# Expert gate and up weights packed into one DRAM tensor and loaded with one DMA per expert, with the ring slots reassigned

A Trainium2 kernel in raw Bass, reviewed for correctness before it was run.

## The reference

~~~python
import math
import jax, jax.numpy as jnp
from jax import lax
import numpy as np
D_MODEL = 1024
BATCH = 1
SEQ = 128
DEPTH = 1
DEC_BATCH = 1
DEC_SEQ = 128
PAST_LEN = 128
GRID_W = 64
D_S5 = 768
S5_H = 16
N_S5_GROUPS = D_S5 // S5_H
S5_STATE = 64
D_FNET = D_MODEL - D_S5
N_FNET_GROUPS = 4
FNET_GW = D_FNET // N_FNET_GROUPS
N_EXPERTS = 32
TOP_K = 4
D_FF = D_MODEL
SWIGLU_LIMIT = 7.0
SWIGLU_ALPHA = 1.702
RMS_EPS = 1e-6
DT_MIN = 1e-3
DT_MAX = 1e-1
POS_TEMP = 10000.0
kernel_name = 'hymba_s5_fnet_moe_diffusion_step'
def rms_norm(x, g):
    xf = x.astype(jnp.float32)
    y = xf * lax.rsqrt(jnp.mean(xf * xf, axis=-1, keepdims=True) + RMS_EPS)
    return (y * g.astype(jnp.float32)).astype(x.dtype)
def grid_pos_embed(n_tokens, dim, dtype):
    rows = n_tokens // GRID_W
    t = jnp.arange(rows * GRID_W)
    r = (t // GRID_W).astype(jnp.float32)
    col = (t % GRID_W).astype(jnp.float32)
    q = dim // 4
    omega = 1.0 / POS_TEMP ** (jnp.arange(q, dtype=jnp.float32) / q)
    def emb(p):
        a = p[:, None] * omega[None, :]
        return jnp.concatenate([jnp.sin(a), jnp.cos(a)], axis=-1)
    return jnp.concatenate([emb(r), emb(col)], axis=-1).astype(dtype)
def cmul(ar, ai, br, bi):
    return ar * br - ai * bi, ar * bi + ai * br
def scan_combine(e1, e2):
    a1r, a1i, b1r, b1i = e1
    a2r, a2i, b2r, b2i = e2
    ar, ai = cmul(a2r, a2i, a1r, a1i)
    br, bi = cmul(a2r, a2i, b1r, b1i)
    return ar, ai, br + b2r, bi + b2i
def s5_mixer(u, init_re, init_im, lam_re, lam_im, log_dt, b_re, b_im, c_re, c_im, d_skip, w_glu):
    bsz, L, _ = u.shape
    uf = u.astype(jnp.float32)
    ug = uf.reshape(bsz, L, N_S5_GROUPS, S5_H)
    y = d_skip.astype(jnp.float32) * uf
    finals_re = []
    finals_im = []
    for d in range(2):
        reverse = d == 1
        dt = jnp.exp(log_dt[d].astype(jnp.float32))[:, None]
        a_re = jnp.minimum(lam_re[d].astype(jnp.float32), -1e-4)
        a_im = lam_im[d].astype(jnp.float32)
        mag = jnp.exp(a_re * dt)
        ab_re = mag * jnp.cos(a_im * dt)
        ab_im = mag * jnp.sin(a_im * dt)
        den = a_re * a_re + a_im * a_im
        nr = ab_re - 1.0
        f_re = (nr * a_re + ab_im * a_im) / den
        f_im = (ab_im * a_re - nr * a_im) / den
        bb_re, bb_im = cmul(f_re[..., None], f_im[..., None],
                            b_re[d].astype(jnp.float32), b_im[d].astype(jnp.float32))
        bu_re = jnp.einsum('blgh,gph->blgp', ug, bb_re)
        bu_im = jnp.einsum('blgh,gph->blgp', ug, bb_im)
        s0r, s0i = cmul(ab_re, ab_im, init_re[:, d].astype(jnp.float32), init_im[:, d].astype(jnp.float32))
        first = L - 1 if reverse else 0
        last = 0 if reverse else L - 1
        bu_re = bu_re.at[:, first].add(s0r)
        bu_im = bu_im.at[:, first].add(s0i)
        a_br = jnp.broadcast_to(ab_re, bu_re.shape)
        a_bi = jnp.broadcast_to(ab_im, bu_im.shape)
        _, _, s_re, s_im = lax.associative_scan(scan_combine, (a_br, a_bi, bu_re, bu_im),
                                                reverse=reverse, axis=1)
        finals_re.append(s_re[:, last])
        finals_im.append(s_im[:, last])
        yd = (jnp.einsum('blgp,ghp->blgh', s_re, c_re[d].astype(jnp.float32))
              - jnp.einsum('blgp,ghp->blgh', s_im, c_im[d].astype(jnp.float32)))
        y = y + yd.reshape(bsz, L, D_S5)
    z = jax.nn.gelu(y)
    out = z * jax.nn.sigmoid(z @ w_glu.astype(jnp.float32))
    return out.astype(u.dtype), jnp.stack(finals_re, axis=1), jnp.stack(finals_im, axis=1)
def fourier_mixer(u, w_fnet):
    bsz, L, _ = u.shape
    ug = u.astype(jnp.float32).reshape(bsz, L, N_FNET_GROUPS, FNET_GW)
    f = jnp.fft.fft2(ug, axes=(1, 3), norm='ortho').real
    out = jnp.einsum('blgc,gce->blge', f, w_fnet.astype(jnp.float32)).reshape(bsz, L, D_FNET)
    return out.astype(u.dtype)
def moe(h, w_router, b_router, w_gate, b_gate, w_up, b_up, w_down, b_down):
    bsz, L, D = h.shape
    t = h.reshape(bsz * L, D)
    logits = t.astype(jnp.float32) @ w_router.astype(jnp.float32) + b_router.astype(jnp.float32)
    top_v, top_i = lax.top_k(logits, TOP_K)
    top_w = jax.nn.softmax(top_v, axis=-1)
    comb = jnp.sum(jax.nn.one_hot(top_i, N_EXPERTS, dtype=jnp.float32) * top_w[..., None], axis=1)
    comb = comb.astype(h.dtype)
    gate = jnp.einsum('td,edf->tef', t, w_gate) + b_gate
    up = jnp.einsum('td,edf->tef', t, w_up) + b_up
    gate = jnp.minimum(gate, SWIGLU_LIMIT)
    up = jnp.clip(up, -SWIGLU_LIMIT, SWIGLU_LIMIT)
    act = (up + 1.0) * gate * jax.nn.sigmoid(SWIGLU_ALPHA * gate) * comb[..., None]
    out = jnp.einsum('tef,efd->td', act, w_down) + comb @ b_down
    return out.reshape(bsz, L, D)
def trunk_layer(x, mod, s_init_re, s_init_im, p):
    shift1, scale1, gate1, shift2, scale2, gate2 = jnp.split(mod, 6, axis=-1)
    h = rms_norm(x, p['norm1_g']) * (1.0 + scale1) + shift1
    proj = h @ p['w_in']
    u_s5 = proj[..., :D_S5]
    u_f = proj[..., D_S5:]
    y_s5, fin_re, fin_im = s5_mixer(u_s5, s_init_re, s_init_im, p['lam_re'], p['lam_im'], p['log_dt'],
                                    p['b_re'], p['b_im'], p['c_re'], p['c_im'], p['d_skip'], p['w_glu'])
    y_f = fourier_mixer(u_f, p['w_fnet'])
    x = x + gate1 * (jnp.concatenate([y_s5, y_f], axis=-1) @ p['w_out'])
    h2 = rms_norm(x, p['norm2_g']) * (1.0 + scale2) + shift2
    x = x + gate2 * moe(h2, p['w_router'], p['b_router'], p['w_gate'], p['b_gate'],
                        p['w_up'], p['b_up'], p['w_down'], p['b_down'])
    return x, fin_re, fin_im
def setup_inputs(seed: int = 0) -> dict:
    key = jax.random.key(seed)
    ks = jax.random.split(key, 32)
    f32 = jnp.float32
    def nrm(k, shape, scale):
        return scale * jax.random.normal(k, shape, f32)
    G, P, H, E, D = N_S5_GROUPS, S5_STATE, S5_H, N_EXPERTS, D_MODEL
    lam_im = jnp.broadcast_to(jnp.pi * jnp.arange(P, dtype=f32), (DEPTH, 2, G, P)) + nrm(ks[7], (DEPTH, 2, G, P), 0.01)
    return {
        'x_prompt': nrm(ks[0], (BATCH, SEQ, D), 1.0),
        'x_sample': nrm(ks[1], (DEC_BATCH, DEC_SEQ, D), 1.0),
        'c': nrm(ks[2], (DEC_BATCH, D), 1.0),
        'state_s5_re': nrm(ks[3], (DEC_BATCH, DEPTH, 2, G, P), 0.3),
        'state_s5_im': nrm(ks[4], (DEC_BATCH, DEPTH, 2, G, P), 0.3),
        'c_ctx': nrm(ks[5], (D,), 1.0),
        'w_ada': nrm(ks[6], (DEPTH, D, 6 * D), D ** -0.5),
        'b_ada': nrm(ks[8], (DEPTH, 6 * D), 0.01),
        'norm1_g': 1.0 + nrm(ks[9], (DEPTH, D), 0.02),
        'w_in': nrm(ks[10], (DEPTH, D, D), D ** -0.5),
        's5_lam_re': -0.5 + nrm(ks[11], (DEPTH, 2, G, P), 0.01),
        's5_lam_im': lam_im,
        's5_log_dt': jax.random.uniform(ks[12], (DEPTH, 2, G), f32, math.log(DT_MIN), math.log(DT_MAX)),
        's5_b_re': nrm(ks[13], (DEPTH, 2, G, P, H), (2 * H) ** -0.5),
        's5_b_im': nrm(ks[14], (DEPTH, 2, G, P, H), (2 * H) ** -0.5),
        's5_c_re': nrm(ks[15], (DEPTH, 2, G, H, P), (2 * P) ** -0.5),
        's5_c_im': nrm(ks[16], (DEPTH, 2, G, H, P), (2 * P) ** -0.5),
        's5_d': nrm(ks[17], (DEPTH, D_S5), 1.0),
        's5_w_glu': nrm(ks[18], (DEPTH, D_S5, D_S5), D_S5 ** -0.5),
        'w_fnet': nrm(ks[19], (DEPTH, N_FNET_GROUPS, FNET_GW, FNET_GW), FNET_GW ** -0.5),
        'w_out': nrm(ks[20], (DEPTH, D, D), D ** -0.5),
        'norm2_g': 1.0 + nrm(ks[21], (DEPTH, D), 0.02),
        'w_router': nrm(ks[22], (DEPTH, D, E), D ** -0.5),
        'b_router': nrm(ks[23], (DEPTH, E), 0.01),
        'w_gate': nrm(ks[24], (DEPTH, E, D, D_FF), D ** -0.5),
        'b_gate': nrm(ks[25], (DEPTH, E, D_FF), 0.01),
        'w_up': nrm(ks[26], (DEPTH, E, D, D_FF), D ** -0.5),
        'b_up': nrm(ks[27], (DEPTH, E, D_FF), 0.01),
        'w_down': nrm(ks[28], (DEPTH, E, D_FF, D), D_FF ** -0.5),
        'b_down': nrm(ks[29], (DEPTH, E, D), 0.01),
        'norm_f_g': 1.0 + nrm(ks[30], (D,), 0.02),
    }
def reference(x_prompt, x_sample, c, state_s5_re, state_s5_im, c_ctx,
              w_ada, b_ada, norm1_g, w_in, s5_lam_re, s5_lam_im, s5_log_dt,
              s5_b_re, s5_b_im, s5_c_re, s5_c_im, s5_d, s5_w_glu, w_fnet, w_out,
              norm2_g, w_router, b_router, w_gate, b_gate, w_up, b_up, w_down, b_down,
              norm_f_g):
    n_prompt = x_prompt.shape[0]
    n_lat = x_sample.shape[1]
    ctx = x_prompt
    lat = x_sample + grid_pos_embed(n_lat, D_MODEL, x_sample.dtype)[None]
    zero_state = jnp.zeros((n_prompt, 2, N_S5_GROUPS, S5_STATE), jnp.float32)
    new_re = []
    new_im = []
    for l in range(DEPTH):
        p = {
            'norm1_g': norm1_g[l], 'w_in': w_in[l],
            'lam_re': s5_lam_re[l], 'lam_im': s5_lam_im[l], 'log_dt': s5_log_dt[l],
            'b_re': s5_b_re[l], 'b_im': s5_b_im[l], 'c_re': s5_c_re[l], 'c_im': s5_c_im[l],
            'd_skip': s5_d[l], 'w_glu': s5_w_glu[l], 'w_fnet': w_fnet[l], 'w_out': w_out[l],
            'norm2_g': norm2_g[l], 'w_router': w_router[l], 'b_router': b_router[l],
            'w_gate': w_gate[l], 'b_gate': b_gate[l], 'w_up': w_up[l], 'b_up': b_up[l],
            'w_down': w_down[l], 'b_down': b_down[l],
        }
        mod_ctx = (jax.nn.silu(c_ctx) @ w_ada[l] + b_ada[l])[None, None, :]
        mod_lat = (jax.nn.silu(c) @ w_ada[l] + b_ada[l])[:, None, :]
        ctx, fin_re, fin_im = trunk_layer(ctx, mod_ctx, zero_state, zero_state, p)
        new_re.append(fin_re)
        new_im.append(fin_im)
        lat, _, _ = trunk_layer(lat, mod_lat, state_s5_re[:, l], state_s5_im[:, l], p)
    y_prompt = rms_norm(ctx, norm_f_g)
    y_sample = rms_norm(lat, norm_f_g)
    new_state_s5_re = jnp.stack(new_re, axis=1)
    new_state_s5_im = jnp.stack(new_im, axis=1)
    return (y_prompt, y_sample, new_state_s5_re, new_state_s5_im)
_drawn_inputs = setup_inputs
def setup_inputs(seed=0):
    import zlib
    import numpy as np
    out = dict(_drawn_inputs(seed))
    spreads = {}
    factors = {'s5_lam_re': 3.835,
     'b_router': 3.139,
     'b_gate': 8.0,
     'b_up': 8.0,
     'b_down': 8.0,
     'norm_f_g': 2.764}
    for name, (base, spread) in spreads.items():
        noise = np.random.default_rng([zlib.crc32(name.encode()), seed]).standard_normal(out[name].shape)
        drawn = base * np.exp(spread * noise) if base else spread * noise
        out[name] = __import__('jax').numpy.asarray(drawn.astype(out[name].dtype))
    for name, factor in factors.items():
        out[name] = (out[name] * factor).astype(out[name].dtype)
    return out
~~~

## The kernel before

This version passed the check below.

Parts that the change does not touch are left out, as marked.

~~~python
import math
from contextlib import ExitStack
import numpy as np
import concourse.bass as bass
from concourse import mybir
F32 = mybir.dt.float32
BF16 = mybir.dt.bfloat16
I32 = mybir.dt.int32
ALU = mybir.AluOpType
ACT = mybir.ActivationFunctionType
AX = mybir.AxisListType
P = 128
D = 1024
L = 128
KD = D // P
CH = 4
NC = L // CH
G = 48
NP = G // 2
HS = 16
ST = 64
DS5 = G * HS
NCT = DS5 // P
TC = 2 * NC
NE = 32
SL_ = 32
NR = NE + 4 * 2 * L // SL_
NRT = NR + 1
HALF = 512
QU = D // 4
MODW = 256
EPS = 1e-6
TWO_PI = 2.0 * math.pi
# ... lines 34 to 36 left out
ROUND_MAGIC = 1.5 * 2.0 ** 23
NSLOT = 12
SCRATCH = 1024
_C = {}
# ... lines 41 to 45 left out
CW = _w
def constant_tile(w_fnet):
# ... lines 48 to 65 left out
    ca = 2 * np.pi * np.outer(np.arange(64), np.arange(64)) / 64
    put("ccbd", np.kron(np.eye(2), np.cos(ca)))
    put("nscbd", -np.kron(np.eye(2), np.sin(ca)))
    put("iota", np.tile(np.arange(256.0), (P, 1)))
    put("eye", np.tile(np.eye(NE), (4, 1)))
    wf = np.zeros((P, 2, P), np.float32)
    for g in range(4):
        o = 64 * (g % 2)
        wf[o:o + 64, g // 2, o:o + 64] = w_fnet[0, g]
    put("wfbd", wf.reshape(P, 2 * P))
    return t
def position_table():
    t = np.arange(L)
    q = D // 4
    omega = (np.float32(1.0) / np.float32(10000.0) ** (np.arange(q, dtype=np.float32) / np.float32(q))).astype(np.float32)
    def emb(p):
        a = p.astype(np.float32)[:, None] * omega[None]
        return np.concatenate([np.sin(a), np.cos(a)], -1)
    lat = np.concatenate([emb(t // 64), emb(t % 64)], -1).astype(np.float32)
    return token_rows(np.zeros((L, D), np.float32), lat)
def token_rows(ctx, lat):
    a = np.stack([ctx, lat]).reshape(2, NC, 2, 2, D)
    return a.transpose(3, 0, 1, 2, 4).reshape(P, 2 * D)
def channel_rows(w):
    return w.reshape(3, 8, 2, HS, -1).transpose(0, 2, 1, 3, 4).reshape(DS5, -1)
def by_partition(w, tiles):
    return w.reshape(tiles, P, -1).transpose(1, 0, 2).reshape(P, -1)
def laid_out(x):
    dp = lambda a: a[0, 0].transpose(0, 2, 1).reshape(P, G) if a.ndim == 5 else a[0].transpose(0, 2, 1).reshape(P, G)
    log_dt = np.repeat(x['s5_log_dt'][0][:, None, :], ST, axis=1).reshape(P, G)
    cond = np.stack([x['c_ctx'], x['c'][0]]).reshape(2, KD, P).transpose(2, 0, 1).reshape(P, 2 * KD)
    params = np.concatenate([dp(x['s5_lam_re']), dp(x['s5_lam_im']), dp(x['state_s5_re']), dp(x['state_s5_im']),
                             log_dt, cond], axis=1)
    b = np.stack([x['s5_b_re'][0], x['s5_b_im'][0]])
    bt = b.transpose(1, 3, 0, 2, 4).reshape(P, 2 * G * HS)
    c = np.stack([x['s5_c_re'][0], x['s5_c_im'][0]])
    ct = c.transpose(1, 4, 0, 2, 3).reshape(P, 2 * G * HS)
    rows = np.concatenate([x['b_ada'][0].reshape(6, 4, MODW), x['norm1_g'][0].reshape(1, 4, MODW),
                           x['norm2_g'][0].reshape(1, 4, MODW)]).transpose(1, 0, 2).reshape(4, 8 * MODW)
    skip = np.zeros((2, HS, NP, HS), np.float32)
    for h in range(HS):
        skip[:, h, :, h] = x['s5_d'][0].reshape(NP, 2, HS)[:, :, h].T
    w_ada = x['w_ada'][0].reshape(2, 4, P, 6, D).transpose(3, 0, 2, 1, 4).reshape(6, 2, P, 4 * D)
    w_glu = channel_rows(channel_rows(x['s5_w_glu'][0]).T).T
    w_out = np.concatenate([channel_rows(x['w_out'][0][:DS5]), x['w_out'][0][DS5:]])
    biases = np.concatenate([x['b_gate'][0], x['b_up'][0], x['b_down'][0]], axis=1)
    down = x['w_down'].reshape(1, NE, 4, P, 2, D).transpose(0, 1, 3, 2, 4, 5).reshape(1, NE, D, D)
    return [("constants", constant_tile(x['w_fnet'])), ("positions", position_table()),
            ("tokens", token_rows(x['x_prompt'][0], x['x_sample'][0])), ("params", params), ("b", bt), ("c", ct),
            ("rows", rows), ("skip", skip.reshape(2, HS, NP * HS)), ("w_ada", w_ada), ("w_in5", by_partition(x['w_in'][0][:, :DS5], KD)),
            ("w_inf", by_partition(x['w_in'][0][:, DS5:], KD)),
            ("w_glu", by_partition(w_glu, NCT)), ("w_out", by_partition(w_out, KD)),
            ("biases", np.tile(biases, (3, 1))), ("w_router", by_partition(x['w_router'][0], KD)),
            ("b_router", x['b_router']), ("w_gate", x['w_gate']), ("w_up", x['w_up']), ("w_down", down),
            ("norm_f_g", x['norm_f_g'])]
def build(nc, cst_d, pos_d, x_d, params_d, b_d, c_d, rows_d, skip_d, w_ada, w_in5, w_inf, w_glu, w_out, biases, w_router,
          b_router, w_gate, w_up, w_down, norm_f_g, y_prompt, y_sample, new_re, new_im):
    ctx = ExitStack()
    with ctx:
        BASE = 128 + SCRATCH
        SLOT = 4 * D * 4
        RING = BASE
        A_OFF = RING + 3 * SLOT
        B_OFF = A_OFF + 25344
        C_OFF = B_OFF + 24576
        W_OFF = C_OFF + 24576
        D_OFF = W_OFF + 18432
        U_OFF = D_OFF + 30720
        X_OFF = RING + 11 * SLOT
        HT_OFF = X_OFF + 8192
        F_OFF = RING + NSLOT * SLOT
        def at(name, off, shape, dt=F32):
            n = int(np.prod(shape[1:])) * (2 if dt == BF16 else 4)
            assert off + n <= 229344, name
            return nc.alloc_sbuf_tensor_at(name, shape, dt, offset=off)
        ring = [at(f"ring{i}", RING + i * SLOT, [P, 4, D]) for i in range(NSLOT)]
        HOME = (((9, 10), (5, 6), (3, 4)), ((7, 8), (1, 2), (11, 0)))
        pairs = {a: at(f"pair{a}", RING + a * SLOT, [P, KD, D]) for a in (1, 3, 5, 7, 9)}
        spare = at("spare", D_OFF, [P, 4, D])
        gm = at("gm", A_OFF, [P, 2, G, CH, HS])
        SL = at("SL", A_OFF, [P, NC + 1, 2, 2 * G])
        prod = at("prod", B_OFF, [P, G, CH, HS])
        pos = at("pos", B_OFF + 12288, [P, 2, D])
        h_tok = at("h_tok", B_OFF + 12288, [P, 2, D])
        uc = at("uc", B_OFF + 12288, [64, G, CH, HS])
        KK = at("KK", B_OFF, [P, 5, NP, HS])
        ufT = at("ufT", B_OFF + 7680, [P, 2, 2, L])
        Zs = at("Zs", B_OFF + 9728, [P, 2, 2, 256])
        braw = at("braw", B_OFF, [96, 3, D])
        T = at("T", B_OFF + 13824, [P, CH, NP, HS])
        Zg = at("Zg", B_OFF + 13824, [P, 3, CH, 8 * HS])
        zT = at("zT", A_OFF, [P, NCT, 256])
        GT = at("GT", C_OFF, [P, 2, NP, P])
        SC = at("SC", C_OFF, [P, 2, 2, NP, 2 * NC])
        w5 = at("w5", RING, [P, KD, DS5])
        wfn = at("wfn", RING + KD * DS5 * 4, [P, KD, D - DS5])
        rb = at("rb", RING, [P, 3, D])
        h_mid = at("h_mid", RING + 12288, [P, D])
        bb = at("bb", W_OFF, [P, 2, G, 3, HS])
        wglu = at("wglu", W_OFF, [P, NCT, DS5])
        ca = at("ca", D_OFF, [P, 2, 5, G, HS])
        wout = at("wout", RING + SLOT, [P, KD, D])
        U = at("U", U_OFF, [P, NP, TC])
        scan_p = at("scan_p", U_OFF + 6144, [P, 2, 2 * G])
        x_tok = at("x_tok", X_OFF, [P, 2, D])
        sc = at("sc", HT_OFF, [P, 16, G])
        Ap = at("Ap", HT_OFF + 3072, [P, 2, 5, G])
        P4 = at("P4", HT_OFF + 4992, [P, 2, CH, G])
        hT = at("hT", HT_OFF, [P, KD, 256])
        ycT = at("ycT", HT_OFF, [P, KD, 256])
        PT = at("PT", F_OFF, [P, 256])
        Fj = at("Fj", F_OFF + 1024, [P, 2, CH, G])
        Aj = at("Aj", F_OFF + 2560, [P, 2, CH, G])
        a4c = at("a4c", F_OFF + 4096, [P, 2, 2, 2 * G])
        scan_w = at("scan_w", F_OFF + 5632, [P, 2, 2, 2 * G])
        modT1 = at("modT1", F_OFF, [P, 2, KD, 2])
        h2 = at("h2", F_OFF, [P, 2, D])
        Bt = at("Bt", F_OFF + 8192, [P, 2, G, HS])
        bias3 = at("bias3", F_OFF + 8192, [96, 3, D], BF16)
        CO = F_OFF + 8192 + 6144
        cst = at("cst", CO, [P, CW])
        CB = CO + _C["triu"][0] * 4
        otmp = at("otmp", CO + _C["ccbd"][0] * 4, [P, HALF])
        selT = at("selT", CB, [P, 2 * P])
        Xs = at("Xs", CB + 1024, [P, QU])
        XT = at("XT", CB + 2048, [P, 2, P])
# ... lines 192 to 194 left out
        MD = CO + CW * 4
# ... lines 196 to 207 left out
        GA = MD + 6 * MODW * 4
# ... lines 209 to 228 left out
        END = RING + HOME[0][0][0] * SLOT
        x_end = at("x_end", END, [P, 2, D])
        g2s = at("g2s", END + 8192, [P, D])
        gfs = at("gfs", END + 12288, [P, D])
        yo = at("yo", RING + SLOT, [P, 2, D])
        sq_end = at("sq_end", RING + SLOT + 8192, [P, D])
        def C(name, rows=slice(None)):
            a, b = _C[name]
            return cst[rows, a:b]
        ps = ctx.enter_context(nc.psum_tensor("ps", [P, 8, HALF], F32))
        x_dram = nc.dram_tensor("x_between", [P, 2 * D], F32, kind="Internal").ap()
        mods_dram = nc.dram_tensor("mod_rows_kept", [2, 4, D], F32, kind="Internal").ap()
        S = {}
        def sem(name):
            if name not in S:
                S[name] = ctx.enter_context(nc.semaphore(name))
            return S[name]
        N_T = 10
        NB = 5
        STAGES = (("m12", 1), ("hT", 4), ("gt0", (6, 0)), ("m1T", (7,)), ("u0", (0, 1)), ("gt0b", (2, 3, 4, 5)), ("gt1", 6),
# ... lines 249 to 252 left out
        for n_, k_ in STAGES:
            first[n_] = len(bank_of)
            for i_ in range(k_ if isinstance(k_, int) else len(k_)):
                b_ = len(bank_of) % NB if isinstance(k_, int) else k_[i_]
                bank_of.append(b_)
                turn_of.append(uses[b_])
                uses[b_] += 1
        bank_full = sem("bank_full")
        bank_drained = [sem(f"bank_drained{b}") for b in range(8)]
        def bank(stage, i=0):
            return ps[:, bank_of[first[stage] + i], :]
        def claim(pe, stage, i=0):
            n = first[stage] + i
            if turn_of[n]:
                pe.wait_ge(bank_drained[bank_of[n]], turn_of[n])
            return bank(stage, i)
        def filled(eng, stage, i=0):
            eng.wait_ge(bank_full, first[stage] + i + 1)
            return bank(stage, i)
        def drained(ins, stage, i=0):
            ins.then_inc(bank_drained[bank_of[first[stage] + i]], 1)
        def emptied(eng, stage, i=0):
            n = first[stage] + i
            eng.wait_ge(bank_drained[bank_of[n]], turn_of[n] + 1)
        OUT = [[ps[:, dq, tau * QU:(tau + 1) * QU] for dq in range(4)] for tau in range(2)]
        pG, pU, pX, pY = (ps[:, b, 0:QU] for b in (4, 5, 6, 7))
        pA, pS, pT = (ps[:, b, QU:2 * QU] for b in (4, 5, 6))
        SPARE = 3
        EARLY = (((1, 0), 0), ((1, 1), 1), ((0, 0), 2), ((0, 1), SPARE), ((2, 0), 2), ((2, 1), 0), ((3, 0), 2), ((3, 1), 0),
                 ((4, 0), 2), ((4, 1), 1), ((5, 0), 0), ((5, 1), 2))
        early_home, early_turn, seen = {}, {}, [0] * 4
        for u_, h_ in EARLY:
            early_home[u_], early_turn[u_] = h_, seen[h_]
            seen[h_] += 1
        early_in = [sem(f"early_in{i}") for i in range(4)]
        early_used = [sem(f"early_used{i}") for i in range(4)]
        def early_tile(unit):
            h = early_home[unit]
            return spare if h == SPARE else ring[h]
        def early_wait(eng, unit):
            eng.wait_ge(early_in[early_home[unit]], 16 * (early_turn[unit] + 1))
            return early_tile(unit)
        def mod_bank(j):
            b, col = ((5, 0), (7, 0), (6, 0), (6, 1), (7, 0), (5, 0))[j]
            return ps[:, b, col * MODW:(col + 1) * MODW]
        block = ctx.enter_context(nc.Block())
        def tok_rows(j, s):
            b = (j % 2) * 64 + s * 32
            return slice(b, b + 32), j // 2
        def store_tokens(eng, j):
            for s, t in ((0, y_prompt), (1, y_sample)):
                rows, tau = tok_rows(j, s)
                eng.dma_start(t[0].rearrange("(c j) d -> j c d", j=CH)[j], yo[rows, tau, :]).then_inc(sem("y_out"), 16)
        W3 = (w_gate, w_up, w_down)
        UNITS = ("gate", "up", "down", "down_end")
        unit_in = [[sem(f"{turn}_expert_{u}_in") for u in UNITS] for turn in ("even", "odd")]
        unit_used = [sem(f"expert_{u}_used") for u in UNITS]
        def apart(turn, m):
            a, b = HOME[turn][m]
            return b != a + 1
        def tile_of(turn, m, k):
            a, b = HOME[turn][m]
            return (ring[a] if k < 4 else ring[b])[:, k % 4] if apart(turn, m) else pairs[a][:, k]
        def whole(w):
            return w.rearrange("(p k) c -> p (k c)", k=KD)
        def half(w, b):
            return w.rearrange("(p b k) c -> b p (k c)", p=P, b=2)[b]
        def lags(eng, g2, jj, i, n, x, m, signal):
            if n:
                r0 = 64 * g2
                eng.dma_start(T[r0 + 16 * jj:r0 + 16 * jj + 16, i:i + n, :, :].rearrange("p i k h -> p (i k h)"),
                              KK[r0 + 16 * x:r0 + 16 * x + 16, m:m + n, :, :].rearrange("p m k h -> p (m k h)"))\
                    .then_inc(sem(signal), 16)
        @block.sync
        def _(sp):
            def load(dst, src, s):
                sp.dma_start(dst, src).then_inc(sem(s), 16)
            def early(unit):
                h, turn = early_home[unit], early_turn[unit]
                if turn:
                    sp.wait_ge(early_used[h], turn)
                sp.dma_start(early_tile(unit)[:, :, :].rearrange("p k c -> p (k c)"), w_ada[unit[0], unit[1]])\
                    .then_inc(early_in[h], 16)
            load(PT[:, :], params_d, "params_in")
            load(cst[:, :], cst_d, "cst_in")
            early((1, 0))
            load(x_tok[:, :, :].rearrange("p t d -> p (t d)"), x_d, "x_in")
            early((1, 1))
            load(pos[:, :, :].rearrange("p t d -> p (t d)"), pos_d, "pos_in")
            load(Bt[:, :, :, :].rearrange("p r g h -> p (r g h)"), b_d, "b_in")
            sp.wait_ge(sem("cleared"), 4)
            for s in range(2):
                load(mod[s:P:32, :], rows_d[:, 0:6 * MODW], "rows_in")
                load(gains[s:P:32, :, :].rearrange("q n i -> q (n i)"), rows_d[:, 6 * MODW:8 * MODW], "rows_in")
            early((0, 0))
            early((0, 1))
            for h in range(2):
                sp.wait_ge(early_used[h], 1)
                load(w5[:, 4 * h:4 * h + 4, :].rearrange("p k c -> p (k c)"), w_in5[:, 4 * h * DS5:4 * (h + 1) * DS5], f"w5_in{h}")
            load(wfn[:, :, :].rearrange("p k c -> p (k c)"), w_inf, "wfn_in")
            for g2 in range(2):
                r0 = 64 * g2 + 32
                load(skip[r0:r0 + 16, :, :].rearrange("p k h -> p (k h)"), skip_d[g2], "skip_in")
            load(wrt[:, :, :].rearrange("p k e -> p (k e)"), w_router, "route_in")
            sp.wait_ge(early_used[SPARE], 1)
            for r in range(2):
                load(ca[:, r, 0, :, :].rearrange("p g h -> p (g h)"), c_d[:, r * G * HS:(r + 1) * G * HS], "c_in")
            early((2, 0))
            sp.wait_ge(bank_full, first["u1"] + 2)
            for unit in ((2, 1), (3, 0), (3, 1), (4, 0)):
                early(unit)
            sp.wait_ge(bank_full, first["uf"] + 1)
            for unit in ((4, 1), (5, 0), (5, 1)):
                early(unit)
            sp.wait_ge(sem("KK_ready"), 4)
            for jj in range(CH):
                lags(sp, 1, jj, 0, jj, 1, 5 - jj, "T_in")
                lags(sp, 1, jj, jj + 1, CH - 1 - jj, 0, 1, "T_in")
            sp.wait_ge(sem("skip_added"), 2)
            for jj in range(CH):
                lags(sp, 1, jj, jj, 1, 2, 0, "T_in")
            load(wglu[:, :, :].rearrange("p k c -> p (k c)"), w_glu, "wglu_in")
            sp.wait_ge(bank_full, first["yf"] + 1)
            load(brt[:, :], b_router, "route_in")
            sp.wait_ge(sem("T_in"), 16 * N_T)
            sp.wait_ge(sem("T_half_in"), 16 * N_T)
            load(braw[:, :, :].rearrange("p n d -> p (n d)"), biases, "braw_in")
            for i in (1, 2):
                sp.wait_ge(early_used[i], seen[i])
            load(wout[:, :, :].rearrange("p k c -> p (k c)"), w_out, "wout_in")
            def prefetch(e, m):
                load_matrix(W3[m][0, e], e, m)
            def load_matrix(w, turn, m):
                a, b = HOME[turn][m]
                sp.dma_start(pairs[a][:, :, :].rearrange("p k c -> p (k c)"), whole(w)).then_inc(unit_in[turn][m], 16)
            def load_half(w, turn, b):
                sp.dma_start(ring[HOME[turn][2][b]][:, :, :].rearrange("p k c -> p (k c)"), half(w, b))\
                    .then_inc(unit_in[turn][2 + b], 16)
            sp.wait_ge(sem("mod_sums"), 4)
            sp.wait_ge(sem("gs2_ready"), 1)
            for s in range(2):
                load(mods_dram[s].rearrange("j (q i) -> q j i", q=4),
                     mod[s:P:32, 2 * MODW:6 * MODW].rearrange("q (j i) -> q j i", j=4), "mods_out")
            sp.wait_ge(early_used[0], seen[0])
            sp.wait_ge(sem("mods_out"), 16 * 2)
            for b in range(4):
                load(rb[32 * b:32 * b + 32, :, :].rearrange("p n d -> p (n d)"),
                     mods_dram[b % 2:b % 2 + 1, 0:3, :].rearrange("s j d -> s (j d)").broadcast_to([32, 3 * D]), "rb_in")
            sp.wait_ge(bank_full, first["y"] + 3)
            prefetch(0, 0)
            sp.wait_ge(sem("bias_ready"), 1)
            sp.wait_ge(bank_full, first["zT"] + 3)
            prefetch(0, 1)
            sp.wait_ge(sem("yc_ready"), 3)
            prefetch(0, 2)
            prefetch(1, 0)
            sp.wait_ge(sem("x2_ready"), 2)
            load(x_dram[:, 0:D], x_tok[:, 0, :], "kept")
            sp.wait_ge(bank_full, first["o3"] + 1)
            prefetch(1, 1)
            sp.wait_ge(sem("x2_ready"), 4)
            load(x_dram[:, D:2 * D], x_tok[:, 1, :], "kept")
            sp.wait_ge(sem("kept"), 16 * 2)
            sp.wait_ge(bank_full, first["lg1"] + 1)
            sp.wait_ge(sem("h2_ready"), 4)
            load_half(w_down[0, 1], 1, 0)
            load_half(w_down[0, 1], 1, 1)
            def rounds_before(e):
                return sp.value_load(tbl[0:1, bass.ds(e + 2 * NRT, 1)], min_val=1, max_val=NR)
            sp.wait_ge(sem("tables"), 1)
            with sp.Fori(1, NE // 2) as pair:
                for turn in range(2):
                    e = 2 * pair + turn
                    done = rounds_before(e - 1)
                    for m in range(2):
                        sp.wait_ge(unit_used[m], done)
                        load_matrix(W3[m][0, bass.ds(e, 1)].rearrange("e f c -> (e f) c"), turn, m)
                    down = w_down[0, bass.ds(e, 1)].rearrange("e f c -> (e f) c")
                    if turn == 0:
                        sp.wait_ge(unit_used[3], done)
                        load_matrix(down, turn, 2)
                    else:
                        for b in range(2):
                            sp.wait_ge(unit_used[2 + b], done)
                            load_half(down, turn, b)
            done = rounds_before(NE - 1)
            sp.wait_ge(unit_used[0], done)
            for b in range(4):
                load(g2s[32 * b:32 * b + 32, :], mods_dram[b % 2:b % 2 + 1, 3, :].broadcast_to([32, D]), "gate2_back")
            load(x_end[:, :, :].rearrange("p t d -> p (t d)"), x_dram, "x_back")
            load(gfs[:, :], norm_f_g.rearrange("(a d) -> a d", a=1).broadcast_to([P, D]), "gainf_back")
            sp.wait_ge(sem("y_ready"), 1)
            for j in (0, 1):
                store_tokens(sp, j)
            sp.wait_ge(sem("y_out"), 16 * 8)
        def loc_out(copy, b, i, d):
            kb, r, g2 = i // 4, i // 2 % 2, i % 2
            at0, rows = g2 * G + 16 * kb, slice(64 * d, 64 * d + 64)
            chunks = b[rows].rearrange("p (c x) -> p c x", x=16)
            return copy(SL[rows, 1:NC + 1, r, at0:at0 + 16], chunks[:, ::-1, :] if d else chunks)
        def uc_out(copy, b, tau, n, jj):
            return copy(uc[:, 24 * n:24 * n + 24, 2 * tau + jj, :],
                        b[64 * jj:64 * jj + 64, 0:384].rearrange("p (g h) -> p g h", h=HS))
        def zt_out(copy, b, kb):
            return copy(zT[:, 2 * kb:2 * kb + 2, :].rearrange("p g (j x) -> p j g x", j=CH),
                        b.rearrange("p (j g x) -> p j g x", j=CH, g=2))
        def one_stream(a, s):
            return a.rearrange("p (a s c) -> p a s c", s=2, c=NC)[:, :, s, :]
        def state_rows(copy, t, d):
            rows = slice(64 * d, 64 * d + 64)
            chunks = slice(NC - 1 - t, NC - 5 - t if t < NC - 4 else None, -1) if d else slice(t, t + 4)
            return copy(SC[rows, :, :, :, :].rearrange("p r g k (s c) -> p (r g k s) c", c=NC)[:, :, chunks],
                        SL[rows, t:t + 4, :, :].rearrange("p t r x -> p (r x) t"))
        @block.gpsimd
        def _(pool):
            pool.memset(mod[:, :], 0.0).then_inc(sem("cleared"), 1)
            pool.memset(gains[:, :, :], 0.0).then_inc(sem("cleared"), 1)
            pool.memset(cs[:, :], 0.0).then_inc(sem("cleared"), 1)
            pool.memset(bb[:, :, :, :, :], 0.0).then_inc(sem("cleared"), 1)
            pool.wait_ge(sem("skip_in"), 32)
            pool.wait_ge(sem("KK_ready"), 4)
            for g2 in range(2):
                r0 = 64 * g2 + 32
                pool.tensor_tensor(KK[r0:r0 + 16, 0, :, :], KK[r0:r0 + 16, 0, :, :], skip[r0:r0 + 16, :, :], ALU.add)\
                    .then_inc(sem("skip_added"), 1)
            for jj in range(CH):
                lags(pool, 0, jj, 0, jj, 1, 5 - jj, "T_half_in")
# ... lines 480 to 504 left out
        def _(pe):
            ident = C("ident")
            def tr(out, src):
                k = src.shape[0]
                return pe.transpose(out, src, ident[0:k, 0:k])
            def full(ins):
                ins.then_inc(bank_full, 1)
# ... lines 512 to 767 left out
                for n in range(2):
                    ins = tr(pT[:, n * P:(n + 1) * P], Xs[:, n::2])
                ins.then_inc(sem("X_turned"), 1)
            pe.wait_ge(sem("mask_ready"), 1)
            b = claim(pe, "rk")
            for tau in range(2):
                ins = pe.matmul(b[0:NE, 64:65], gt[:, tau, :], C("ones")[:, 0:1], start=(tau == 0), stop=(tau == 1))
            pe.matmul(b[:, 0:NE], C("triu"), gt[:, 0, :], start=True, stop=True)
            pe.matmul(b[:, NE:2 * NE], C("ones"), gt[:, 0, :], start=True, stop=False)
            ins = pe.matmul(b[:, NE:2 * NE], C("triu"), gt[:, 1, :], start=False, stop=True)
            full(ins)
            pe.wait_ge(sem("rounds_ready"), 1)
            b = claim(pe, "cu")
            full(pe.matmul(b[0:NE, 0:1], C("triu", slice(0, NE))[:, 0:NE], cnt[:, 1:2], start=True, stop=True))
            pe.wait_ge(sem("h2_ready"), 4)
            gather(0)
            pe.wait_ge(sem("cmp_ready"), 1)
            b = claim(pe, "tb")
            pe.matmul(b[0:1, 0:NRT], C("ones", slice(0, NE))[:, 0:1], cmp[:, 0:NRT], start=True, stop=True)
            pe.matmul(b[0:1, NRT:2 * NRT], cnt[:, 1:2], cmp[:, 0:NRT], start=True, stop=True)
            pe.matmul(b[0:1, 2 * NRT + NE:2 * NRT + NE + 1], cnt[:, 1:2], C("ones", slice(0, NE))[:, 0:1], start=True, stop=True)
            full(pe.matmul(b[0:1, 2 * NRT:2 * NRT + NE], cnt[:, 1:2], C("triu", slice(0, NE))[:, 0:NE],
                           start=True, stop=True))
            turn_x(0)
            pe.wait_ge(sem("tables"), 1)
            total = pe.value_load(tbl[0:1, 2 * NRT + NE:2 * NRT + NE + 1], min_val=NE, max_val=NR)
            def scatter(r):
                pe.wait_ge(sem("ys_ready"), r + 2)
                pe.wait_ge(sem("selT_ready"), r + 2)
                for tau in range(2):
                    for dq in range(4):
                        rows = slice(32 * dq, 32 * dq + 32)
                        ins = pe.matmul(OUT[tau][dq], selT[rows, tau * P:(tau + 1) * P], ys[rows, :],
                                        start=False, stop=False, skip_group_check=True)
                ins.then_inc(sem("scattered"), 1)
            def expert_round(R, pair, turn):
                pe.wait_ge(sem("XT_ready"), R + 1)
                pe.wait_ge(sem("selb_ready"), R + 1)
                for m, out in ((0, pG), (1, pU)):
                    if m == 1:
                        pe.wait_ge(sem("selT_ready"), R + 1)
                    for fq in range(4):
                        pe.matmul(out[32 * fq:32 * fq + 32, :], selb[:, :], bias3[:, m, fq * QU:(fq + 1) * QU],
                                  start=True, stop=False, skip_group_check=True)
                    for k in range(KD):
                        if k == 0:
                            pe.wait_ge(unit_in[turn][m], 16 * pair + 16)
                        for fq in range(4):
                            ins = pe.matmul(out[32 * fq:32 * fq + 32, :], XT[:, k % 2, (k // 2) * 32:(k // 2) * 32 + 32],
                                            tile_of(turn, m, k)[:, fq * QU:(fq + 1) * QU], start=False,
                                            stop=(k == KD - 1), skip_group_check=True)
                    ins.then_inc(unit_used[m], 1)
                    if m == 0:
                        gather(R + 1)
                scatter(R - 1)
                for dq in range(4):
                    ins = pe.matmul(pY[32 * dq:32 * dq + 32, :], selb[:, :], bias3[:, 2, dq * QU:(dq + 1) * QU],
                                    start=True, stop=False, skip_group_check=True)
                ins.then_inc(sem("selb_free"), 1)
                pe.wait_ge(sem("act_ready"), R + 1)
                for n in range(2):
                    ins = tr(pA[:, n * P:(n + 1) * P], acts[:, n::2])
                ins.then_inc(sem("act_turned"), 1)
                turn_x(R + 1)
                pe.wait_ge(sem("selw_ready"), R + 1)
                for tau in range(2):
                    ins = tr(pS[:, tau * P:(tau + 1) * P], selw[:, tau, :, :].rearrange("p a b -> p (a b)"))
                ins.then_inc(sem("sel_turned"), 1)
                pe.wait_ge(sem("actT_ready"), R + 1)
                for k in range(KD):
                    if k == 0 or k == 4 and apart(turn, 2):
                        pe.wait_ge(unit_in[turn][2 + k // 4], 16 * pair + 16)
                    for dq in range(4):
                        ins = pe.matmul(pY[32 * dq:32 * dq + 32, :], actT[:, k % 2, (k // 2) * 32:(k // 2) * 32 + 32],
                                        tile_of(turn, 2, k)[:, dq * QU:(dq + 1) * QU], start=False, stop=(k == KD - 1),
                                        skip_group_check=True)
                    if k % 4 == 3:
                        ins.then_inc(unit_used[2 + k // 4], 1)
            for bb_ in range(8):
                if uses[bb_]:
                    pe.wait_ge(bank_drained[bb_], uses[bb_])
            pe.wait_ge(sem("out_cleared"), 4)
            def round_start(e):
                return pe.value_load(tbl[0:1, bass.ds(e + 2 * NRT, 1)], min_val=0, max_val=NR)
            with pe.Fori(0, NE // 2) as pair:
                for turn in range(2):
                    e = 2 * pair + turn
                    with pe.Fori(round_start(e), round_start(e + 1)) as R:
                        expert_round(R, pair, turn)
            scatter(total - 1)
        @block.scalar
        def _(act):
            def copy_signal(dst, src, stage, i, s):
                drained(act.copy(dst, src), stage, i)
                emptied(act, stage, i)
                act.sem_inc(sem(s), 1)
# ... lines 864 to 939 left out
            def mod_sum(j):
                act.wait_ge(sem("mod_filled"), max(j, 3) + 1)
                act.activation(mod[:, j * MODW:(j + 1) * MODW], mod_bank(j), ACT.Identity, bias=1.0 if j == 4 else 0.0)\
                    .then_inc(sem("mod_sums"), 1)
            act.wait_ge(sem("ca_ready"), 1)
# ... lines 945 to 1009 left out
            act.wait_ge(sem("fso_ready"), 1)
            for r, t in ((0, new_re), (1, new_im)):
                for g2 in range(2):
                    act.dma_start(t.rearrange("a b d (k g) p -> (a b g) k d p", g=2)[g2],
# ... lines 1014 to 1045 left out
            with act.Fori(0, total) as R:
# ... lines 1047 to 1050 left out
                act.copy(selT[:, :], pS).then_inc(sem("selT_ready"), 1)
                act.wait_ge(unit_used[3], R + 1)
                act.copy(ys[:, :], pY).then_inc(sem("ys_ready"), 1)
            act.activation(ss[:, 2:3], ss[:, 6:7], ACT.Sqrt)
# ... lines 1055 to 1066 left out
        def _(dve):
# ... lines 1068 to 1105 left out
            A = lambda r, m: Ap[:, r, m, :]
# ... lines 1107 to 1193 left out
            for i in range(12):
                link(loc_out(dve.tensor_copy, filled(dve, "loc", i), i, 1))
                dve.wait_ge(sem("loc_ready_act"), i + 1)
                dve.sem_inc(bank_drained[bank_of[first["loc"] + i]], 1)
            def both(step):
                return SL[:, step, :, :]
            for step in range(NC):
                link(dve.tensor_tensor(scan_w[:, :, :, :], a4c[:, :, :, :],
                                       both(step).unsqueeze(1).broadcast_to([P, 2, 2, 2 * G]), ALU.mult))
                link(dve.tensor_tensor(scan_p[:, :, :], scan_w[:, 0, :, :], scan_w[:, 1, ::-1, :], ALU.add))
                dve.tensor_tensor(both(step + 1), both(step + 1), scan_p[:, :, :], ALU.add).then_inc(sem("state"), 1)
                dve.wait_ge(sem("state"), step + 1)
            state_rows(dve.tensor_copy, NC - 4, 1).then_inc(sem("states_laid"), 1)
# ... lines 1207 to 1287 left out
            def bias_row(e):
                dve.tensor_copy(selb[:, :], cst[0:96, bass.ds(e + _C["eye"][0], 1)].broadcast_to([96, SL_]))\
                    .then_inc(sem("selb_ready"), 1)
            bias_row(0)
# ... lines 1292 to 1304 left out
            def expert_of(r):
                e = dve.value_load(tbl[0:1, bass.ds(r, 1)], min_val=0, max_val=NE - 1)
                base = dve.value_load(tbl[0:1, bass.ds(r + NRT, 1)], min_val=0, max_val=256 - SL_)
                return e, cst[:, bass.ds(base + lo, SL_)]
            def select(r):
                e, slots = expert_of(r)
                for tau in range(2):
                    ins = dve.tensor_scalar(sel[:, tau, :], slots, rank[:, tau, bass.ds(e, 1)], None, ALU.is_equal)
                ins.then_inc(sem("sel_ready"), 1)
                return e
            def select_weighted(r):
                e, slots = expert_of(r)
                for tau in range(2):
                    ins = dve.tensor_scalar(selw[:, tau, :, :], slots.unsqueeze(1).broadcast_to([P, 4, SL_]),
                                            rank[:, tau, bass.ds(e, 1)], comb[:, tau, bass.ds(e, 1)],
                                            ALU.is_equal, ALU.mult)
                ins.then_inc(sem("selw_ready"), 1)
            with dve.Fori(0, total) as R:
                dve.wait_ge(sem("gathered"), R + 1)
                e1 = select(R + 1)
                select_weighted(R)
                dve.wait_ge(unit_used[0], R + 1)
                dve.tensor_scalar(gcl[:, :], pG, 7.0, None, ALU.min).then_inc(sem("gcl_ready"), 1)
                dve.wait_ge(unit_used[1], R + 1)
                dve.tensor_scalar(upc[:, :], pU, 7.0, -7.0, ALU.min, ALU.max).then_inc(sem("upc_ready"), 1)
                dve.wait_ge(sem("upc_ready"), R + 1)
# ... lines 1331 to 1358 left out
_OUTS = [(1, L, D), (1, L, D), (1, 1, 2, G, ST), (1, 1, 2, G, ST)]
def kernel(**inputs):
# ... lines 1361 to 1364 left out
    for name, a in laid_out({k: np.asarray(v) for k, v in inputs.items()}):
        a = np.ascontiguousarray(a)
        arrays[f"in_{name}"] = a
        args.append(nc.dram_tensor(f"in_{name}", a.shape, mybir.dt.from_np(a.dtype), kind="ExternalInput").ap())
    for i, shape in enumerate(_OUTS):
        args.append(nc.dram_tensor(f"out_{i}", shape, F32, kind="ExternalOutput").ap())
# ... lines 1371 to 1374 left out
~~~

## The change

In the streamed expert loop, each expert's gate and up matrices should arrive in one 8 MiB DMA in place of two of 4 MiB, which means fewer DMAs and fixed costs. On the host the two matrices are concatenated per partition row into `w_both`. `HOME` is permuted so that gate and up of one turn fill four adjacent ring slots, seen as `quads`. The first two experts are still prefetched matrix by matrix as slots come free, so prefetches are reordered to hit the same slots at the same moments.

~~~diff
--- before.py
+++ after.py
@@ -108,19 +108,20 @@
     w_ada = x['w_ada'][0].reshape(2, 4, P, 6, D).transpose(3, 0, 2, 1, 4).reshape(6, 2, P, 4 * D)
     w_glu = channel_rows(channel_rows(x['s5_w_glu'][0]).T).T
     w_out = np.concatenate([channel_rows(x['w_out'][0][:DS5]), x['w_out'][0][DS5:]])
     biases = np.concatenate([x['b_gate'][0], x['b_up'][0], x['b_down'][0]], axis=1)
+    both = np.concatenate([x['w_gate'].reshape(NE, P, KD * D), x['w_up'].reshape(NE, P, KD * D)], axis=2)
     down = x['w_down'].reshape(1, NE, 4, P, 2, D).transpose(0, 1, 3, 2, 4, 5).reshape(1, NE, D, D)
     return [("constants", constant_tile(x['w_fnet'])), ("positions", position_table()),
             ("tokens", token_rows(x['x_prompt'][0], x['x_sample'][0])), ("params", params), ("b", bt), ("c", ct),
             ("rows", rows), ("skip", skip.reshape(2, HS, NP * HS)), ("w_ada", w_ada), ("w_in5", by_partition(x['w_in'][0][:, :DS5], KD)),
             ("w_inf", by_partition(x['w_in'][0][:, DS5:], KD)),
             ("w_glu", by_partition(w_glu, NCT)), ("w_out", by_partition(w_out, KD)),
             ("biases", np.tile(biases, (3, 1))), ("w_router", by_partition(x['w_router'][0], KD)),
-            ("b_router", x['b_router']), ("w_gate", x['w_gate']), ("w_up", x['w_up']), ("w_down", down),
+            ("b_router", x['b_router']), ("w_both", both), ("w_down", down),
             ("norm_f_g", x['norm_f_g'])]
 def build(nc, cst_d, pos_d, x_d, params_d, b_d, c_d, rows_d, skip_d, w_ada, w_in5, w_inf, w_glu, w_out, biases, w_router,
-          b_router, w_gate, w_up, w_down, norm_f_g, y_prompt, y_sample, new_re, new_im):
+          b_router, w_both, w_down, norm_f_g, y_prompt, y_sample, new_re, new_im):
     ctx = ExitStack()
     with ctx:
         BASE = 128 + SCRATCH
         SLOT = 4 * D * 4
@@ -138,9 +139,9 @@
             n = int(np.prod(shape[1:])) * (2 if dt == BF16 else 4)
             assert off + n <= 229344, name
             return nc.alloc_sbuf_tensor_at(name, shape, dt, offset=off)
         ring = [at(f"ring{i}", RING + i * SLOT, [P, 4, D]) for i in range(NSLOT)]
-        HOME = (((9, 10), (5, 6), (3, 4)), ((7, 8), (1, 2), (11, 0)))
+        HOME = (((7, 8), (9, 10), (5, 6)), ((1, 2), (3, 4), (11, 0)))
         pairs = {a: at(f"pair{a}", RING + a * SLOT, [P, KD, D]) for a in (1, 3, 5, 7, 9)}
         spare = at("spare", D_OFF, [P, 4, D])
         gm = at("gm", A_OFF, [P, 2, G, CH, HS])
         SL = at("SL", A_OFF, [P, NC + 1, 2, 2 * G])
@@ -302,9 +303,9 @@
         def store_tokens(eng, j):
             for s, t in ((0, y_prompt), (1, y_sample)):
                 rows, tau = tok_rows(j, s)
                 eng.dma_start(t[0].rearrange("(c j) d -> j c d", j=CH)[j], yo[rows, tau, :]).then_inc(sem("y_out"), 16)
-        W3 = (w_gate, w_up, w_down)
+        quads = {a: at(f"quad{a}", RING + a * SLOT, [P, 2 * KD, D]) for a in (1, 7)}
         UNITS = ("gate", "up", "down", "down_end")
         unit_in = [[sem(f"{turn}_expert_{u}_in") for u in UNITS] for turn in ("even", "odd")]
         unit_used = [sem(f"expert_{u}_used") for u in UNITS]
         def apart(turn, m):
@@ -380,12 +381,16 @@
             for i in (1, 2):
                 sp.wait_ge(early_used[i], seen[i])
             load(wout[:, :, :].rearrange("p k c -> p (k c)"), w_out, "wout_in")
             def prefetch(e, m):
-                load_matrix(W3[m][0, e], e, m)
-            def load_matrix(w, turn, m):
+                src = w_both[e, :, m * KD * D:(m + 1) * KD * D] if m < 2 else whole(w_down[0, e])
+                load_matrix(src, e, m)
+            def load_matrix(src, turn, m):
                 a, b = HOME[turn][m]
-                sp.dma_start(pairs[a][:, :, :].rearrange("p k c -> p (k c)"), whole(w)).then_inc(unit_in[turn][m], 16)
+                sp.dma_start(pairs[a][:, :, :].rearrange("p k c -> p (k c)"), src).then_inc(unit_in[turn][m], 16)
+            def load_both(src, turn):
+                sp.dma_start(quads[HOME[turn][0][0]][:, :, :].rearrange("p k c -> p (k c)"), src)\
+                    .then_inc(unit_in[turn][0], 16)
             def load_half(w, turn, b):
                 sp.dma_start(ring[HOME[turn][2][b]][:, :, :].rearrange("p k c -> p (k c)"), half(w, b))\
                     .then_inc(unit_in[turn][2 + b], 16)
             sp.wait_ge(sem("mod_sums"), 4)
@@ -398,19 +403,19 @@
             for b in range(4):
                 load(rb[32 * b:32 * b + 32, :, :].rearrange("p n d -> p (n d)"),
                      mods_dram[b % 2:b % 2 + 1, 0:3, :].rearrange("s j d -> s (j d)").broadcast_to([32, 3 * D]), "rb_in")
             sp.wait_ge(bank_full, first["y"] + 3)
-            prefetch(0, 0)
+            prefetch(0, 1)
             sp.wait_ge(sem("bias_ready"), 1)
             sp.wait_ge(bank_full, first["zT"] + 3)
-            prefetch(0, 1)
+            prefetch(0, 2)
             sp.wait_ge(sem("yc_ready"), 3)
-            prefetch(0, 2)
-            prefetch(1, 0)
+            prefetch(0, 0)
+            prefetch(1, 1)
             sp.wait_ge(sem("x2_ready"), 2)
             load(x_dram[:, 0:D], x_tok[:, 0, :], "kept")
             sp.wait_ge(bank_full, first["o3"] + 1)
-            prefetch(1, 1)
+            prefetch(1, 0)
             sp.wait_ge(sem("x2_ready"), 4)
             load(x_dram[:, D:2 * D], x_tok[:, 1, :], "kept")
             sp.wait_ge(sem("kept"), 16 * 2)
             sp.wait_ge(bank_full, first["lg1"] + 1)
@@ -423,15 +428,14 @@
             with sp.Fori(1, NE // 2) as pair:
                 for turn in range(2):
                     e = 2 * pair + turn
                     done = rounds_before(e - 1)
-                    for m in range(2):
-                        sp.wait_ge(unit_used[m], done)
-                        load_matrix(W3[m][0, bass.ds(e, 1)].rearrange("e f c -> (e f) c"), turn, m)
+                    sp.wait_ge(unit_used[1], done)
+                    load_both(w_both[bass.ds(e, 1)].rearrange("e p x -> (e p) x"), turn)
                     down = w_down[0, bass.ds(e, 1)].rearrange("e f c -> (e f) c")
                     if turn == 0:
                         sp.wait_ge(unit_used[3], done)
-                        load_matrix(down, turn, 2)
+                        load_matrix(whole(down), turn, 2)
                     else:
                         for b in range(2):
                             sp.wait_ge(unit_used[2 + b], done)
                             load_half(down, turn, b)
@@ -810,9 +814,9 @@
                         pe.matmul(out[32 * fq:32 * fq + 32, :], selb[:, :], bias3[:, m, fq * QU:(fq + 1) * QU],
                                   start=True, stop=False, skip_group_check=True)
                     for k in range(KD):
                         if k == 0:
-                            pe.wait_ge(unit_in[turn][m], 16 * pair + 16)
+                            pe.wait_ge(unit_in[turn][m], 16 * pair + 16 if m == 0 else 16)
                         for fq in range(4):
                             ins = pe.matmul(out[32 * fq:32 * fq + 32, :], XT[:, k % 2, (k // 2) * 32:(k // 2) * 32 + 32],
                                             tile_of(turn, m, k)[:, fq * QU:(fq + 1) * QU], start=False,
                                             stop=(k == KD - 1), skip_group_check=True)
~~~

## The check

The check is the build for the chip, then a run in the instruction-level simulator with its race detector on. The run must end, and the outputs must be finite and agree with the reference within bounds. The ways it can end:

A. it passes
B. a data race: two accesses to the same memory (SBUF, PSUM or DRAM) that nothing orders, a PSUM bank conflict among them
C. a semaphore race: a wait that different increments can meet, or an increment or clear that is not ordered with a wait and can change what the wait sees
D. deadlock or hang: instructions wait on each other for ever, whether the build finds the cycle, the simulator stops, or the run times out
E. NaN or inf turns up in an output or on the way
F. wrong values: finite, but they differ from the reference by more than the check allows
G. a read of memory that was never written or still holds another tile's data, or an access out of bounds
H. the build refuses the kernel: no space, an operand or instruction that the hardware rules do not allow, or a check of the builder such as low-precision accumulation
I. the chip stops the program with an error

## The review, before the run

**Prefetch slots against the older buffers.** This is the largest risk, because the ring aliases `gm`, `SL`, `zT`, `GT`, `wglu`, `ca`, `U` and `wout`. The slots written after each wait, old against new:
- After `first["y"] + 3`: old (0,0) at 9,10; new (0,1) at 9,10.
- After `bias_ready` and `first["zT"] + 3`: old (0,1) at 5,6; new (0,2) at 5,6.
- After `yc_ready` 3: old (0,2) at 3,4 and (1,0) at 7,8; new (0,0) at 7,8 and (1,1) at 3,4.
- After `first["o3"] + 1`: old (1,1) at 1,2; new (1,0) at 1,2.
- The odd down halves stay at 11 and 0.

Every wait guards the same bytes as before.

**Steady-state reuse.** `load_both` for expert e overwrites gate and up of e−2 behind `sp.wait_ge(unit_used[1], done)`, where `done` is the number of rounds of experts 0..e−2. Up follows gate on PE in every round. Matmuls complete in program order (the Trainium skill's TensorE page), and the kernel already relied on this by signalling only on the last of 32 matmuls. So `unit_used[1]` also covers the gate reads, and dropping the `unit_used[0]` wait is safe. Down at 5,6 still waits for `unit_used[3]`, and the odd halves for `unit_used[2 + b]`.

**Arrival counts.** `unit_in[turn][0]` gets 16 from its prefetch and 16 from each `load_both`. At pair p that is 16p+16, the value awaited for m = 0. `unit_in[turn][1]` gets 16 once, and m = 1 awaits the constant 16; the conditional expression parses as `(16 * pair + 16) if m == 0 else 16`. For p ≥ 1 the up bytes are covered by the m = 0 wait, which PE passes first in the same round. Two increments of one semaphore are never in flight together: the next `load_both` needs `unit_used[1]`, which PE signals only after its waits on the earlier arrivals. The declared `min_val=NE` on `total` fits at least one round per expert, as before, though it does not prove it.

**Deadlock.** Loading e needs only e−2 finished, and e−1 is already queued. PE waits on `unit_in` only inside the expert rounds, so the later arrival of gate 0 blocks nothing upstream.

**Layout.** `reshape(NE, P, KD * D)` puts row p·8+k at position k of partition p, which matches `whole`. Gate fills columns 0..8191 and up 8192..16383. `quads[7]` spans slots 7–10, so gate lands in `pairs[7]` and up in `pairs[9]`; `quads[1]` gives `pairs[1]` and `pairs[3]`. The prefetch slices select the same halves. The order of `laid_out` matches the new `build` signature, and `both` there does not clash with the later `both(step)`.

**Tail buffers.** `END` follows `HOME[0][0][0]` from slot 9 to slot 7, still the even gate. `wait_ge(unit_used[0], rounds_before(NE - 1))` proves that gate 30 has been read, and PE had already waited for the DMA that filled it. Expert 31 uses 1–4, 11 and 0. `yo` and `sq_end` in slot 1 now overlay the odd gate, which is read earlier than the odd up that was there. Their writers are not shown, but the result needs the last scatter.

**Bounds.** `quad7` ends at 1152 + 11·16384 = 181376, under 229344. `bass.ds(e, 1)` reaches 31 of 32. Merging `(e p)` with a unit e is contiguous.

**Least trusted place.** The `load_both` DMA has rows of exactly 64 KiB per partition, where the largest before was 32 KiB. The skill's DMA page treats rows *longer* than 64 KiB as the ones needing to be cut, and 16384 elements divide evenly if a cut is made. The slowest dimension stays 128, so descriptors per engine remain few. A builder or simulator limit strictly below 64 KiB with no splitting is the remaining doubt.

**Numerics.** Matmul order, operands and accumulation flags are unchanged.

Chances: A 88%, B 3%, C 1%, D 2%, E 0.5%, F 2%, G 1%, H 2%, I 0.5%.

Forecast: A

## The result

The version read memory that it had not written, or went out of bounds.

~~~text
RuntimeError: Attempt to read data for sbuf tensor pair7_64 (id: 21) accessed memory that's potentially conflicting with
  - quad7_154 (line 141, 
~~~

## The repair

A later version passed the same check. Against the failing version:

~~~diff
--- before.py
+++ after.py
@@ -135,19 +135,19 @@
         X_OFF = RING + 11 * SLOT
         HT_OFF = X_OFF + 8192
         F_OFF = RING + NSLOT * SLOT
         def at(name, off, shape, dt=F32):
             n = int(np.prod(shape[1:])) * (2 if dt == BF16 else 4)
             assert off + n <= 229344, name
             return nc.alloc_sbuf_tensor_at(name, shape, dt, offset=off)
         ring = [at(f"ring{i}", RING + i * SLOT, [P, 4, D]) for i in range(NSLOT)]
         HOME = (((7, 8), (9, 10), (5, 6)), ((1, 2), (3, 4), (11, 0)))
-        pairs = {a: at(f"pair{a}", RING + a * SLOT, [P, KD, D]) for a in (1, 3, 5, 7, 9)}
+        pairs = {a: at(f"pair{a}", RING + a * SLOT, [P, KD, D]) for a in (5,)}
         spare = at("spare", D_OFF, [P, 4, D])
         gm = at("gm", A_OFF, [P, 2, G, CH, HS])
         SL = at("SL", A_OFF, [P, NC + 1, 2, 2 * G])
         prod = at("prod", B_OFF, [P, G, CH, HS])
         pos = at("pos", B_OFF + 12288, [P, 2, D])
         h_tok = at("h_tok", B_OFF + 12288, [P, 2, D])
         uc = at("uc", B_OFF + 12288, [64, G, CH, HS])
         KK = at("KK", B_OFF, [P, 5, NP, HS])
         ufT = at("ufT", B_OFF + 7680, [P, 2, 2, L])
@@ -307,18 +307,20 @@
         quads = {a: at(f"quad{a}", RING + a * SLOT, [P, 2 * KD, D]) for a in (1, 7)}
         UNITS = ("gate", "up", "down", "down_end")
         unit_in = [[sem(f"{turn}_expert_{u}_in") for u in UNITS] for turn in ("even", "odd")]
         unit_used = [sem(f"expert_{u}_used") for u in UNITS]
         def apart(turn, m):
             a, b = HOME[turn][m]
             return b != a + 1
         def tile_of(turn, m, k):
             a, b = HOME[turn][m]
+            if m < 2:
+                return quads[HOME[turn][0][0]][:, m * KD + k]
             return (ring[a] if k < 4 else ring[b])[:, k % 4] if apart(turn, m) else pairs[a][:, k]
         def whole(w):
             return w.rearrange("(p k) c -> p (k c)", k=KD)
         def half(w, b):
             return w.rearrange("(p b k) c -> b p (k c)", p=P, b=2)[b]
         def lags(eng, g2, jj, i, n, x, m, signal):
             if n:
                 r0 = 64 * g2
                 eng.dma_start(T[r0 + 16 * jj:r0 + 16 * jj + 16, i:i + n, :, :].rearrange("p i k h -> p (i k h)"),
@@ -380,19 +382,20 @@
             load(braw[:, :, :].rearrange("p n d -> p (n d)"), biases, "braw_in")
             for i in (1, 2):
                 sp.wait_ge(early_used[i], seen[i])
             load(wout[:, :, :].rearrange("p k c -> p (k c)"), w_out, "wout_in")
             def prefetch(e, m):
                 src = w_both[e, :, m * KD * D:(m + 1) * KD * D] if m < 2 else whole(w_down[0, e])
                 load_matrix(src, e, m)
             def load_matrix(src, turn, m):
                 a, b = HOME[turn][m]
-                sp.dma_start(pairs[a][:, :, :].rearrange("p k c -> p (k c)"), src).then_inc(unit_in[turn][m], 16)
+                dst = pairs[a] if m == 2 else quads[HOME[turn][0][0]][:, m * KD:(m + 1) * KD]
+                sp.dma_start(dst[:, :, :].rearrange("p k c -> p (k c)"), src).then_inc(unit_in[turn][m], 16)
             def load_both(src, turn):
                 sp.dma_start(quads[HOME[turn][0][0]][:, :, :].rearrange("p k c -> p (k c)"), src)\
                     .then_inc(unit_in[turn][0], 16)
             def load_half(w, turn, b):
                 sp.dma_start(ring[HOME[turn][2][b]][:, :, :].rearrange("p k c -> p (k c)"), half(w, b))\
                     .then_inc(unit_in[turn][2 + b], 16)
             sp.wait_ge(sem("mod_sums"), 4)
             sp.wait_ge(sem("gs2_ready"), 1)
             for s in range(2):
~~~

## Which parts matter

Each of these was run through the same check:

- only the part of the repair at lines 316 to 316 (from `return (ring[a] if k < 4 else ring[b])[:, k % 4] if apart(turn, m) els`) of the failing version: read memory that it had not written, or went out of bounds ("RuntimeError: Attempt to read data for sbuf tensor quad7_154 (id: 110) accessed memory that's potentially conflicting with /   - pair7_64 (line 141, ")
- only the part of the repair at lines 389 to 389 (from `sp.dma_start(pairs[a][:, :, :].rearrange("p k c -> p (k c)"), src).the`) of the failing version: read memory that it had not written, or went out of bounds, as before
- the repair without its part at lines 144 to 144 (from `pairs = {a: at(f"pair{a}", RING + a * SLOT, [P, KD, D]) for a in (1, 3`) of the failing version: passed the check

## Why

**The fault.** The change gives the same SBUF bytes two tensor names and uses both. `quads[7]` starts at slot 7 and covers slots 7–10. `pairs[7]` covers slots 7–8 and `pairs[9]` covers 9–10. In the steady loop the writer is

`sp.dma_start(quads[HOME[turn][0][0]][:, :, :].rearrange("p k c -> p (k c)"), src)`

but the reader, `tile_of`, was left alone and for gate and up still returns `pairs[a][:, k]`. The simulator refuses a matmul's read through one tensor of bytes that another tensor wrote last.

**Order of events.** Gate and up of experts 0 and 1 are prefetched by `load_matrix`, which writes `pairs`, so PE reads them through the tensor that wrote them. The first write through a quad is the first trip of `sp.Fori(1, NE // 2)`, with turn 0 and e = 2. It covers `quad7`, that is `pair7` and `pair9` together.

At pair = 1, turn 0, PE waits for `unit_in[0][0]` to reach 16·1 + 16 = 32: 16 from the prefetch and 16 from this DMA. It then reads the gate for k = 0 through `pairs[7]`. Those bytes now belong to `quad7`, and the message names exactly this couple: `pair7_64` read, `quad7_154` in conflict. "line 141" is the common `return nc.alloc_sbuf_tensor_at(...)` in `at`, not the place of the read.

**Why the write counts, not the overlap.** The repair without its part at line 144 still allocates `pair7` under `quad7`, and it passed. In the version before, `ring7` and `pair7` overlapped as well, and it passed.

**What the repair does.** Two parts act together:
- `return quads[HOME[turn][0][0]][:, m * KD + k]` makes PE read gate and up through the quad.
- `dst = pairs[a] if m == 2 else quads[HOME[turn][0][0]][:, m * KD:(m + 1) * KD]` makes the prefetch write through the quad too.

Neither suffices alone. With only the read changed, `quad7` is read while `pair7` still owns the bytes. That fits expert 0, whose gate the prefetch wrote through `pair7`. With only the prefetch changed, every gate and up byte is written through a quad and read through a pair, and the run fails in the same class.

The part at line 144, which cuts `pairs` to `(5,)`, is only tidying. After the other two parts only `pairs[5]` is used, for the even down matrix.

**Cure or silence.** The repaired accesses go to the same addresses. A slot is 16384 bytes and a matrix is KD·D·4 = 32768 bytes, two slots, so `quads[7][:, KD + k]` and `pairs[9][:, k]` are the same place. No wait, count or layout changed. The repair therefore satisfies the checker's rule of one tensor for write and read; nothing shown suggests that the data read was ever wrong.

**Not part of the fault.** The new `HOME`, the reordered prefetches, `w_both`, the single wait on `unit_used[1]` and the constant 16 for up all stand unchanged in the version that passed.

**Not settled.** The message is cut short, so any further conflicting tensors and the line of the read are not visible. That the first refused read is expert 2's gate follows from counting the code; the printed text does not say it. The message of the run with only line 389 is not printed.

## On a chip

Probably no harm on a chip: both names reach the same addresses, PE waits for the DMA's full count before it reads, and the repair changes neither addresses nor waits. On that showing only the checker objects. This rests on the code and on the repaired version passing; no skill page speaks to it, and the failing version was not run on a chip.

## The review in hindsight

The step that went wrong is "`quads[7]` spans slots 7–10, so gate lands in `pairs[7]` and up in `pairs[9]`". It is correct as byte arithmetic, and the review stopped there. It assumed without checking that bytes written under one tensor name may be read under another, although the simulator refuses a matmul's read of bytes that belong to another tensor.

Listing the writer's and the reader's tensor for each slot would have shown it. In the old code `load_matrix` wrote `pairs` and `tile_of` read `pairs`; `load_half` wrote `ring` and `tile_of` read `ring` for the odd down matrix. The change adds a third family, `quads`, with one writer, `load_both`, and no reader at all. A tensor that is written and never read by its own name is visible in the diff.

The review's opening question, which older buffers lie under each slot, was the right kind, but it asked only when slots are free and not under which name they are read. G got 1%, and the least trusted place was the 64 KiB row, which the passing version keeps. Its checks of counts, waits and layout agree with the repair, which left them as they were.

## What to carry to other kernels

When a change adds a new view over memory placed by hand, list for every byte range the tensor that last wrote it and the tensor that reads it, and require the same one, even where addresses and semaphores are right. Overlapping allocations alone passed here; a write through one and a read through the other did not. When a loop's loads move to a new view, move the reads and also the prefetches that feed its first trips: each move alone failed.
